# A change to a kernel

A Trainium2 kernel in raw Bass. Each change is traced through the code before it is run; then its result is given, and at the end why.

## The inputs

From the reference program:

~~~python
D_MODEL = 1024
BATCH = 1
SEQ = 256
DEPTH = 4
DEC_BATCH = 8
DEC_SEQ = 4
PAST_LEN = 1024
PAGE_SIZE = 128
N_MIXERS = 3
N_NSA = (DEPTH + 2) // 3
N_RWKV = (DEPTH + 1) // 3
N_HGRN = DEPTH // 3
D_FF = 4 * D_MODEL
D_PLE = 256
NORM_EPS = 1e-6
ROPE_THETA = 10000.0
NEG_INF = -1e30
NSA_HEADS = 16
NSA_KV_HEADS = 4
NSA_HEAD_DIM = D_MODEL // NSA_HEADS
NSA_GROUP = NSA_HEADS // NSA_KV_HEADS
NSA_KV_WIDTH = NSA_KV_HEADS * NSA_HEAD_DIM
NSA_IN_WIDTH = NSA_HEADS * NSA_HEAD_DIM + 6 * NSA_KV_WIDTH + 3 * NSA_HEADS
CMP_BLOCK = 32
CMP_HIDDEN = 4 * NSA_HEAD_DIM
SEL_BLOCK = 64
N_SELECT = 16
WINDOW = 512
NSA_Q_BLOCK = 16
FORCE_SCORE = 1e4
RWKV_HEAD_DIM = 64
RWKV_HEADS = D_MODEL // RWKV_HEAD_DIM
DECAY_LORA = 64
AAA_LORA = 64
GATE_LORA = 160
LNX_EPS = 64e-5
HGRN_EXPAND = 128
HGRN_HEADS = D_MODEL // HGRN_EXPAND
HGRN_HEAD_DIM = D_MODEL // HGRN_HEADS
HGRN_CHUNK = 32
kernel_name = 'hybrid_nsa_rwkv7_hgrn2_step'
~~~

The reference program's inputs, by name, type and shape:

~~~text
x_prompt: float32 [1, 256, 1024]
x_sample: float32 [8, 4, 1024]
cache_cmp: float32 [2, 80, 128, 2, 4, 64]
cache_slc: float32 [2, 80, 128, 2, 4, 64]
cache_win: float32 [2, 8, 512, 2, 4, 64]
state_rwkv_shift: float32 [1, 8, 1024]
state_rwkv_wkv: float32 [1, 8, 16, 64, 64]
state_hgrn: float32 [1, 8, 8, 128, 128]
page_table: int32 [8, 8]
p_prompt: float32 [4, 1, 256, 256]
p_sample: float32 [4, 8, 4, 256]
norm_mix: float32 [4, 1024]
norm_ffn: float32 [4, 1024]
w_up: float32 [4, 1024, 4096]
w_down: float32 [4, 4096, 1024]
w_ple: float32 [4, 256, 1024]
w_ple_gate: float32 [4, 1024, 1024]
nsa_w_in: float32 [2, 1024, 2608]
nsa_g_q: float32 [2, 64]
nsa_g_ks: float32 [2, 64]
nsa_g_kw: float32 [2, 64]
nsa_g_kc: float32 [2, 64]
nsa_cmp_pe: float32 [2, 2, 32, 64]
nsa_cmp_w1: float32 [2, 2, 2048, 256]
nsa_cmp_w2: float32 [2, 2, 256, 64]
nsa_w_out: float32 [2, 1024, 1024]
rwkv_mu: float32 [1, 6, 1024]
rwkv_w_r: float32 [1, 1024, 1024]
rwkv_w_k: float32 [1, 1024, 1024]
rwkv_w_v: float32 [1, 1024, 1024]
rwkv_w_o: float32 [1, 1024, 1024]
rwkv_w0: float32 [1, 1024]
rwkv_w1: float32 [1, 1024, 64]
rwkv_w2: float32 [1, 64, 1024]
rwkv_a0: float32 [1, 1024]
rwkv_a1: float32 [1, 1024, 64]
rwkv_a2: float32 [1, 64, 1024]
rwkv_g1: float32 [1, 1024, 160]
rwkv_g2: float32 [1, 160, 1024]
rwkv_k_k: float32 [1, 1024]
rwkv_k_a: float32 [1, 1024]
rwkv_r_k: float32 [1, 16, 64]
rwkv_lnx_w: float32 [1, 1024]
rwkv_lnx_b: float32 [1, 1024]
hgrn_w_in: float32 [1, 1024, 4096]
hgrn_gn: float32 [1, 128]
hgrn_w_o: float32 [1, 1024, 1024]
hgrn_lower_bounds: float32 [4, 1024]
~~~

## The kernel

This version passes the check below. Parts that the changes do not touch are left out, as marked.

~~~python
from contextlib import ExitStack, contextmanager
import numpy as np
import concourse.bass as bass
from concourse import mybir
F32 = mybir.dt.float32
F32R = mybir.dt.float32r
I32 = mybir.dt.int32
ALU = mybir.AluOpType
ACT = mybir.ActivationFunctionType
AX = mybir.AxisListType
P = 128
D = 1024
KT = D // P
SEQ = 256
DB, DT = 8, 4
NS = DB * DT
N = SEQ + NS
CH = 128
# ... lines 19 to 24 left out
HD = 64
NH = D // HD
KVH = 4
GQ = NH // KVH
PAST = 1024
PAGE = 128
NPG = PAST // PAGE
CB = 32
NCP = SEQ // CB
NCS = PAST // CB
CMPH = 256
# ... lines 36 to 43 left out
HB = 64
HLEVELS = 6
def shape_constants():
# ... lines 47 to 84 left out
    for ch in range(NCH):
# ... lines 86 to 108 left out
    slot = p // NCP
    c["slotmask"] = (slot[:, None] == np.arange(NH)[None, :]) * 1.0
    return {k: np.ascontiguousarray(v, dtype=np.float32) for k, v in c.items()}
def half_masks(c):
    return np.stack([c[n][:, :HB] + c[n][:, HB:] for n in ["ident"] + [f"lvl{lv}" for lv in range(HLEVELS)]], 1)
def columns(table):
    at, out = 0, {}
# ... lines 116 to 144 left out
class Steps:
    def __init__(self, eng, own):
        self.eng, self.own, self.n = eng, own, {}
    def __call__(self, ins, sem=None):
        sem = self.own if sem is None else sem
        self.n[id(sem)] = self.n.get(id(sem), 0) + 1
        ins.then_inc(sem, 1)
        self.eng.wait_ge(sem, self.n[id(sem)])
        return ins
NAMES = iter(range(10000))
@contextmanager
def Phase(nc, names):
    tag = next(NAMES)
    sems = {n: nc.alloc_semaphore(f"{n}_{tag}") for n in names.split()}
    with nc.Block(no_gpsimd_drain=True) as block:
        yield {"block": block, **sems}
    nc.clear_and_free_semaphores(list(sems.values()))
    nc.all_engine_barrier(sem_only=True)
def scratch(nc, name, shape, dt=F32):
    return nc.sbuf_tensor(f"{name}_{next(NAMES)}", shape, dt)
@contextmanager
def split_buffers(nc):
    with scratch(nc, "uh", [P, KT, N], F32R) as uh, scratch(nc, "ul", [P, KT, N], F32R) as ul, \
            scratch(nc, "parts", [P, NHIGH, 2, QW], F32R) as parts:
        yield uh, ul, parts
class Chip:
    def __init__(self, nc, dram, ctx):
        self.nc, self.dram = nc, dram
        sb = lambda name, shape: ctx.enter_context(nc.sbuf_tensor(name, shape, F32))
        self.h = sb("h", [P, KT, N])
        self.u = sb("u", [P, KT, N])
        self.ring = sb("ring", [P, SLOTS, QW])
        self.par = sb("par", [P, NPAR])
        self.cols, self.ncols = columns(shape_constants())
        self.const = sb("const", [P, self.ncols])
        self.bank = [ctx.enter_context(nc.psum_tensor(f"bank{b}", [P, 512], F32)) for b in range(8)]
        self.loaded = [ctx.enter_context(nc.semaphore(f"loaded{j}")) for j in range(SLOTS)]
# ... lines 182 to 187 stand in the diff
        return self.const[0:rows, at:at + w]
    def p(self, name, j=0, w=None):
        at, full = PARAMS[name]
        return self.par[:, at + j:at + j + (full if w is None else w)]
def load_quarter(ch, sp, q):
    if q < len(PLAN):
        w = PLAN[q][1]
        sp.dma_start(ch.ring[:, q % SLOTS, 0:w], ch.dram["wts"][q, :, 0:w]).then_inc(ch.loaded[q % SLOTS], 16)
# ... lines 196 to 201 left out
def ring(ch, q, w=QW):
    return ch.ring[:, q % SLOTS, 0:w]
def act_high(ch, act, first, t, hl, used, made):
# ... lines 205 to 208 left out
    act.activation(hl[:, t % depth, 0, :], ring(ch, first + t), ACT.Copy).then_inc(made, 1)
def dve_low(ch, dve, first, t, hl, made, split):
    at = t % hl.shape[1]
    dve.wait_ge(made, t + 1)
    dve.tensor_tensor(hl[:, at, 1, :], ring(ch, first + t), hl[:, at, 0, :].bitcast(F32), ALU.subtract).then_inc(split, 1)
# ... lines 214 to 218 left out
        mm = pe.matmul(out, wl, src_h(k), start=False, stop=(stop and k == 7))
    return mm
NORM = " squared summed mean rooted inverted normed cut_high cut_low"
def norm_squares(s, act, src, sq):
    for k in range(KT):
        act.activation(sq[:, k, :], src[:, k, :], ACT.Square).then_inc(s["squared"], 1)
# ... lines 225 to 227 left out
def norm_high(s, act, out, high):
    for k in range(KT):
        act.wait_ge(s["normed"], k + 1)
        act.activation(high[:, k, :], out[:, k, :], ACT.Copy).then_inc(s["cut_high"], 1)
# ... lines 232 to 234 left out
        mm = pe.matmul(ch.bank[0][:, 0:N], ch.c("ones"), sq[:, k, :], start=(k == 0), stop=(k == KT - 1))
# ... lines 236 to 239 left out
def norm_scale(ch, s, dve, src, out, r, gain):
# ... lines 241 to 243 left out
    for k in range(KT):
        if gain is None:
            ins = dve.tensor_tensor(out[:, k, :], src[:, k, :], r[:, :], ALU.mult)
        else:
            ins = dve.scalar_tensor_tensor(out[:, k, :], src[:, k, :], ch.p(gain, k, 1), r[:, :], ALU.mult, ALU.mult)
        ins.then_inc(s["normed"], 1)
# ... lines 250 to 253 left out
def first_highs(ch, s, act, first, hl, used, high_made, sq, rms, high):
    norm_squares(s, act, ch.h, sq)
    act_high(ch, act, first, 0, hl, used, high_made)
    norm_root(s, act, rms)
    norm_high(s, act, ch.u, high)
    for t in range(1, NHIGH):
        act_high(ch, act, first, t, hl, used, high_made)
# ... lines 261 to 267 left out
def norm_phase(ch, src, out, gain=None, parts=None):
# ... lines 269 to 291 left out
def tail_phase(ch, i):
# ... lines 293 to 296 left out
    with scratch(nc, "hidden_high", [P, DFF // P, N], F32R) as hh, scratch(nc, "hidden_low", [P, DFF // P, N], F32R) as hl, \
# ... lines 298 to 301 left out
        src, pw = ch.u, ch.u
# ... lines 303 to 312 left out
        with Phase(nc, "p_loaded p_high p_low src_high src_low high_made split used ple_done pw_copied evicted cut_high cut_low "
                       "squared summed_up total_done mean rooted inverted hidden hidden_low gated mixed added") as s:
            @s["block"].sync
            def _(sp):
                sp.dma_start(pT[:, :, :], ch.dram["ple"][i]).then_inc(s["p_loaded"], 16)
                refill(ch, sp, first, TAIL, s["split"])
            @s["block"].tensor
            def _(pe):
                bank = lambda e: ch.bank[e % STREAM_BANKS][:, 0:N]
                def room(e):
# ... lines 323 to 330 left out
                for n in range(OUT, PLE):
                    pe.wait_ge(s["split"], n + 1)
# ... lines 333 to 378 left out
            def _(act):
# ... lines 380 to 387 left out
                def cut(norm, t):
                    act.wait_ge(s["evicted"], (0, 40)[norm] + t + 1)
                    if norm:
                        act.activation(uh[:, t, :], ch.h[:, t, :], ACT.Copy).then_inc(s["cut_high"], 1)
                    else:
                        act.activation(uh[:, t, :], ch.h[:, t, :], ACT.Copy, scale=ch.p(gain, t, 1)).then_inc(s["cut_high"], 1)
                    if t == 0:
                        if norm:
                            act.wait_ge(s["total_done"], 1)
                        act.activation(total[:, :], ch.h[:, t, :], ACT.Square).then_inc(s["squared"], 1)
                    else:
                        if t >= 3:
                            act.wait_ge(s["summed_up"], (KT - 1) * norm + t - 2)
                        act.activation(sq[:, t % 2, :], ch.h[:, t, :], ACT.Square).then_inc(s["squared"], 1)
# ... lines 402 to 446 left out
            def _(dve):
                def low(n):
                    dve.wait_ge(s["high_made"], n + 1)
                    dve.tensor_tensor(parts[:, n % NHIGH, 1, :], ring(ch, first + n), parts[:, n % NHIGH, 0, :].bitcast(F32), ALU.subtract).then_inc(s["split"], 1)
# ... lines 451 to 453 left out
                def cut(norm, t):
                    dve.wait_ge(s["cut_high"], KT * norm + t + 1)
                    high = uh[:, t, :].bitcast(F32)
                    if norm:
                        dve.tensor_tensor(ul[:, t, :], ch.h[:, t, :], high, ALU.subtract).then_inc(s["cut_low"], 1)
                    else:
                        dve.scalar_tensor_tensor(ul[:, t, :], ch.h[:, t, :], ch.p(gain, t, 1), high, ALU.mult, ALU.subtract).then_inc(s["cut_low"], 1)
                    if t:
                        dve.wait_ge(s["squared"], KT * norm + t + 1)
                        dve.wait_ge(s["summed_up"], (KT - 1) * norm + t - 1)
                        dve.tensor_tensor(total[:, :], total[:, :], sq[:, t % 2, :], ALU.add).then_inc(s["summed_up"], 1)
# ... lines 465 to 536 left out
def hgrn_mixer(ch, i):
    nc, dram = ch.nc, ch.dram
    first = FIRST[f"h_in{i}"]
    with ExitStack() as ctx:
# ... lines 541 to 561 left out
                act.sem_inc(s["room"], 8)
# ... lines 563 to 612 left out
        with Phase(nc, "dve pool cleared logged scanned later earlier exped q_factors k_factors products picked") as s:
# ... lines 614 to 665 left out
            def _(pool):
# ... lines 667 to 671 left out
                def exponents(lv):
                    for t0, cnt, at in groups(lv):
                        half = 1 << lv
                        _, early, anchor = pairs(b, t0, cnt, half)
                        out = t2[:, :, at:at + cnt // 2].rearrange("p h (m f) -> p h m f", f=half)
                        pool.tensor_tensor(out, anchor.broadcast_to(tuple(early.shape)), early, ALU.subtract).then_inc(s["earlier"], 1)
# ... lines 678 to 731 left out
        with Phase(nc, "turned emptied") as s:
            jobs = [(src, dst, c, half) for src, dst in ((KD, ktok), (v, vtok)) for c in range(3) for half in range(2)]
            @s["block"].tensor
            def _(pe):
                for n, (src, dst, c, half) in enumerate(jobs):
                    if n >= 8:
                        pe.wait_ge(s["emptied"], n - 7)
                    rows = CH if c < 2 else NS
# ... lines 740 to 744 left out
            def _(act):
                for n, (src, dst, c, half) in enumerate(jobs):
                    rows = CH if c < 2 else NS
# ... lines 748 to 885 left out
def half_inverse(nc, ch, half, G, Lm, X, XT, T1, Lc):
# ... lines 887 to 889 left out
    rows = [slice(HB * b, HB * b + HB) for b in range(2)]
# ... lines 891 to 972 left out
def rwkv_mixer(ch, i):
    nc, dram = ch.nc, ch.dram
    first = FIRST[f"rkv{i}"]
    with ExitStack() as ctx:
# ... lines 977 to 985 left out
        with scratch(nc, "xh", [P, 2, KT, N], F32R) as xh, scratch(nc, "xl", [P, 2, KT, N], F32R) as xl, \
# ... lines 987 to 1000 left out
            def _(dve):
# ... lines 1002 to 1012 left out
                def cut(n, t):
                    dve.wait_ge(s["x_high"], 8 * n + t + 1)
                    x = (x1, x2)[n % 2][:, t, :]
                    dve.tensor_tensor(xl[:, n % 2, t, :], x, xh[:, n % 2, t, :].bitcast(F32), ALU.subtract).then_inc(s["x_low"], 1)
# ... lines 1017 to 1069 left out
            def _(act):
                act.sem_inc(s["room"], 8)
# ... lines 1072 to 1089 left out
                for n, dst in enumerate((w, a, g)):
                    for t in range(KT):
                        tt = 28 + 8 * n + t
                        act.wait_ge(s["done"], tt + 1)
                        src = ch.bank[tt % 8][:, 0:N]
# ... lines 1095 to 1169 left out
        for c in range(3):
            decode = c == 2
            T = NS if decode else CH
# ... lines 1173 to 1176 left out
            ident = ch.c("ident", T)[:, 0:T]
            head = lambda h: (h // 2, slice(HD * (h % 2), HD * (h % 2) + HD))
            if decode:
# ... lines 1180 to 1182 left out
                WY = Lm[0:2 * NS, :, :].rearrange("p a b -> p (a b)")
            with Phase(nc, "dve zeroed turned emptied paired masked loaded stored") as s:
# ... lines 1185 to 1195 left out
                def _(pe):
                    for n in range(6):
                        src, half = (a, k, v)[n // 2], n % 2
# ... lines 1199 to 1226 left out
                def _(dve):
# ... lines 1228 to 1230 left out
                    if decode:
# ... lines 1232 to 1234 left out
                        for h in range(NH):
                            m = h // 2
                            at = (m % 4) * 4 * T
                            src = ch.bank[2 * (h % 2) + m // 4][0:T, at:at + 4 * T].rearrange("p (j m t) -> p j m t", j=2, m=2)
# ... lines 1239 to 1313 left out
            par = lambda x, q: x[0:T, :].rearrange("p (m two d) -> p two m d", two=2, d=HD)[:, q, :, :]
            with Phase(nc, "dve wide_done gathered reduced scaled w_done w_copied u_done u_copied y_done y_copied s_done stored umasked added") as s:
# ... lines 1316 to 1367 left out
                def _(act):
                    if not decode:
                        act.wait_ge(s["w_done"], 1)
                        for q in range(2):
                            act.activation(par(W, q), ch.bank[q][0:T, :].rearrange("p (m d) -> p m d", d=HD), ACT.Copy).then_inc(s["w_copied"], 1)
                    act.wait_ge(s["u_done"], 1)
                    for q in range(2):
                        act.activation(U[0:T, 512 * q:512 * (q + 1)], ch.bank[2 + q][0:T, :], ACT.Copy).then_inc(s["u_copied"], 1)
                    act.wait_ge(s["y_done"], 1)
                    for q in range(2):
                        for f in range(2):
                            pp = slice(HD * q, HD * (q + 1))
                            act.activation(yT[pp, 4 * f:4 * f + 4, tok], ch.bank[4 + 2 * q + f][pp, 0:4 * T].rearrange("p (m t) -> p m t", m=4),
                                           ACT.Copy).then_inc(s["y_copied"], 1)
                    act.wait_ge(s["y_copied"], 4)
                @s["block"].vector
                def _(dve):
                    step = Steps(dve, s["dve"])
                    if decode:
                        for h in range(NH):
# ... lines 1388 to 1390 left out
                            dve.tensor_reduce(WY[:, hc(h)].unsqueeze(2), wide[h % 2].rearrange("p (b i) -> p i b", b=DB), AX.X, ALU.add).then_inc(s["reduced"], 1)
                        dve.wait_ge(s["w_done"], 1)
                        dve.wait_ge(s["reduced"], NH)
                        for q in range(2):
                            own = WY[NS:2 * NS, :].rearrange("p (m two d) -> p two m d", two=2, d=HD)[:, q, :, :]
                            step(dve.tensor_tensor(par(W, q), ch.bank[q][0:T, :].rearrange("p (m d) -> p m d", d=HD), own, ALU.add), s["w_copied"])
                        dve.wait_ge(s["u_copied"], 2)
                        for h in range(NH):
# ... lines 1399 to 1404 left out
                            for m in ([h // 2 - 1] if h % 2 and h > 1 else []) + ([h // 2] if h == NH - 1 else []):
# ... lines 1406 to 1409 left out
                                step(dve.tensor_tensor(S0[:, m, :, :], S0[:, m, :, :], ec[:, m, NCH:].unsqueeze(2).broadcast_to((P, DB, HD)), ALU.mult), s["added"])
# ... lines 1411 to 1420 left out
                def _(sp):
                    if decode:
                        for m in range(1, KT, 2):
                            sp.wait_ge(s["added"], m + 1)
                            sp.dma_start(dram["wkv_s"][:, m - 1:m + 1], S0[:, m - 1:m + 1]).then_inc(s["stored"], 16)
                        sp.wait_ge(s["stored"], 16 * KT // 2)
        halves = [slice(0, KT // 2), slice(KT // 2, KT)]
        with Phase(nc, "dve summed centred squared sum2 meaned logged rooted prod summed3") as s:
# ... lines 1429 to 1469 left out
                    dve.wait_ge(s["rooted"], f + 1)
                    step(dve.tensor_tensor(yT[:, half, :], yT[:, half, :], x2[:, half, :], ALU.mult))
                    step(dve.tensor_tensor(u[:, half, :], yT[:, half, :], v[:, half, :], ALU.add))
SCALE = HD ** -0.5
NBLK = DB * NCS + NCP
NORMED = 12
PAIRS = CB // 2
NCB = PAGE // CB
# ... lines 1478 to 1484 stand in the diff
OWN = KVH * NCP + 1
TINY = 1.1754944e-38
def cut(region, at, *shape):
    ap = region[:, at:at + int(np.prod(shape))]
    if len(shape) == 1:
        return ap
    names = "abcd"[:len(shape)]
    return ap.rearrange(f"p ({' '.join(names)}) -> p {' '.join(names)}", **dict(zip(names, shape)))
def load_pair(ch, sp, n_, dst, pt, bp):
    for b2 in range(2):
        b = 2 * bp + b2
        for j in range(NPG):
            page = sp.value_load(pt[0:1, b * NPG + j:b * NPG + j + 1], min_val=0, max_val=79)
            sp.dma_start(dst[:, b2, j, :].unsqueeze(1), ch.dram[f"slc{n_}"][bass.ds(page, 1), :, :].rearrange("a p c -> p a c")).then_inc(ch.pair_loaded[bp % 2], 16)
        sp.dma_start(dst[:, b2, NPG:, :], ch.dram[f"winT{n_}"][b]).then_inc(ch.pair_loaded[bp % 2], 16)
def load_cmp(ch, sp, n_, xp, pt, c, first=0, last=CPG):
    with sp.Fori(first // 4, last // 4) as g:
        for m in range(4):
            page = sp.value_load(pt[0:1, bass.ds(g * 4 + (c * CPG + m), 1)], min_val=0, max_val=79)
            src = ch.dram[f"cmp{n_}"][bass.ds(page, 1), :, :].rearrange("a p c -> p a c")
            sp.dma_start(xp[:, c % 2, bass.ds(g * 4 + m, 1), :], src).then_inc(ch.cmp_loaded[c % 2], 16)
def nsa_mixer(ch, i):
    nc, dram = ch.nc, ch.dram
    n_ = i // 3
    first = FIRST[f"nsa_in{i}"]
    nsa_before = ch.nsa_done
    with ExitStack() as ctx:
        sb = lambda name, shape, dt=F32: ctx.enter_context(scratch(nc, name, shape, dt))
        shared = sb("shared", [P, 2 * NT * 4 * P])
        q, qr = cut(shared, 0, KT, N), cut(shared, KT * N, KT, N)
        kv = cut(shared, 2 * KT * N, 12, N)
        spare = (2 * KT + 12) * N
        gl = sb("gl", [48, N])
        cmpT = sb("cmpT", [P, 4, NBLK])
# ... lines 1519 to 1531 stand in the diff
                sp.wait_ge(s["pt_loaded"], 16)
                for t in range(20):
                    sp.wait_ge(s["split"], t + 1)
# ... lines 1535 to 1540 stand in the diff
            @s["block"].tensor
            def _(pe):
                norm_sum(ch, s, pe, sq)
                pe.wait_ge(s["cut_low"], KT)
                for n in range(20):
                    pe.wait_ge(s["split"], n + 1)
                    pe.wait_ge(s["room"], n + 1)
                    pe_quarter(pe, n, parts, ch.bank[n % 8][:, 0:N], lambda k: uh[:, k, :], lambda k: ul[:, k, :]).then_inc(s["done"], 1)
                pe.wait_ge(s["gates_split"], 1)
                pe.wait_ge(s["room"], 21)
# ... lines 1551 to 1554 left out
                mm.then_inc(s["gates_done"], 1)
            @s["block"].scalar
            def _(act):
                act.sem_inc(s["room"], 8)
                first_highs(ch, s, act, first, parts, s["done"], s["high_made"], sq, rms, uh)
                for n in range(NHIGH, 20 + LAG):
                    if n < 20:
                        act_high(ch, act, first, n, parts, s["done"], s["high_made"])
                    elif n == 20:
                        wait_loaded(ch, act, first + 20)
                        act.wait_ge(s["done"], 17)
                        act.activation(parts[:, 20 % NHIGH, 0, 0:KT * 48], ring(ch, first + 20, KT * 48), ACT.Copy).then_inc(s["gates_high"], 1)
                    if n >= LAG:
                        t = n - LAG
                        act.wait_ge(s["done"], t + 1)
                        act.activation(q[:, t, :] if t < KT else kv[:, t - KT, :], ch.bank[t % 8][:, 0:N], ACT.Copy).then_inc(s["room"], 1)
                act.wait_ge(s["gates_done"], 1)
                act.activation(gl[:, :], ch.bank[4][0:48, 0:N], ACT.Sigmoid).then_inc(s["room"], 1)
                act.wait_ge(s["room"], 8 + 21)
            @s["block"].vector
            def _(dve):
# ... lines 1576 to 1605 stand in the diff
                    load_cmp(ch, sp, n_, xp, pt, c)
                sp.wait_ge(s["rotated"], NORMED)
                sp.dma_start(dram[f"rows{n_}"], kv[:, :, :]).then_inc(s["rows_out"], 16)
# ... lines 1609 to 1628 stand in the diff
                        if z == 0:
                            pe.wait_ge(ch.cmp_loaded[c % 2], 16 * CPG * (2 * nsa_before + c // 2 + 1))
                            if y >= 2:
                                pe.wait_ge(s["hid_made"], y - 1)
                        for m in range(4 * z, 4 * z + 4):
                            mh, j = m // 16, m % 16
                            mm = pe.matmul(ch.bank[y % 2][:, mh * CPG * PGC:(mh + 1) * CPG * PGC], wt(e, j, mh),
# ... lines 1636 to 1646 stand in the diff
                        pe.wait_ge(s["hid_made"], y + 1)
                        if y >= 2:
                            pe.wait_ge(s["copied"], y - 1)
                        for mh in range(2):
                            mm = pe.matmul(ch.bank[2 + y % 2][0:HD, 0:CPG * PGC], w2[:, y % 2, mh, :], hid[:, y % 2, mh, :], start=(mh == 0), stop=(mh == 1))
                        mm.then_inc(s["stored"], 1)
                    for t in range(NORMED):
                        if x == sum_slot(t):
# ... lines 1655 to 1662 left out
                            pe.matmul(ch.bank[7][:, 0:N], ch.c("rot"), qtile(t), start=True, stop=True).then_inc(s["turned"], 1)
            @s["block"].scalar
            def _(act):
                def square(t):
                    if t >= NSQ:
                        act.wait_ge(s["rotated"], t - NSQ + 1)
                    act.activation(sq[t % NSQ], qtile(t), ACT.Square).then_inc(s["squared"], 1)
                for t in range(NSQ):
# ... lines 1671 to 1681 stand in the diff
                        if y >= 2:
                            act.wait_ge(s["stored"], y - 1)
                        for mh in range(2):
                            ins = act.activation(hid[:, y % 2, mh, :], ch.bank[y % 2][:, mh * CPG * PGC:(mh + 1) * CPG * PGC],
                                                 ACT.Gelu_apprx_tanh, bias=bias[:, y % 2, mh:mh + 1])
                        ins.then_inc(s["hid_made"], 1)
                    for t in range(NORMED):
                        if x == sum_slot(t) + 1:
                            act.wait_ge(s["meaned"], t + 1)
                            act.activation(sq[t % NSQ], sq[t % NSQ], ACT.Sqrt).then_inc(s["rooted"], 1)
                        if t >= NSQ and x == sum_slot(t) - 4:
                            square(t)
# ... lines 1694 to 1708 stand in the diff
                        if x == sum_slot(t):
                            dve.wait_ge(s["summed"], t + 1)
                            dve.tensor_scalar(sq[j], ch.bank[6][:, 0:N], 1.0 / HD, EPS, ALU.mult, ALU.add).then_inc(s["meaned"], 1)
                        if x == sum_slot(t) + 2:
                            dve.wait_ge(s["rooted"], t + 1)
                            step(dve.reciprocal(sq[j], sq[j]), s["inverted"])
                            gain = f"{'gq' if t < KT else 'gks' if t < 10 else 'gkw'}{n_}"
                            dve.scalar_tensor_tensor(qtile(t), qtile(t), ch.p(gain), sq[j], ALU.mult, ALU.mult).then_inc(s["normed"], 1)
                        if x == turn_slot(t):
                            dve.wait_ge(s["turned"], t + 1)
                            dve.wait_ge(s["normed"], t + 1)
# ... lines 1720 to 1735 stand in the diff
                        dve.wait_ge(s["stored"], y + 1)
                        for g in range(KVH):
                            dst = cmpT[64 * (g % 2):64 * (g % 2) + 64, 2 * e + g // 2, c * CPG * NCB:(c + 1) * CPG * NCB]
                            src = ch.bank[2 + y % 2][0:HD, 0:CPG * PGC].rearrange("p (a g b) -> p a g b", g=KVH, b=NCB)[:, :, g, :]
                            ins = dve.tensor_copy(dst.rearrange("p (a b) -> p a b", b=NCB), src)
                        ins.then_inc(s["copied"], 1)
                dve.wait_ge(s["copied"], UNITS)
                dve.wait_ge(s["rotated"], NORMED)
        ch.nsa_done += 1
        early.close()
        kcn = sb("kcn", [P, 2, NBLK])
        vcs = sb("vcs", [NCS, DB, 2 * P])
        vbd = cut(shared, spare, KT, P)
# ... lines 1749 to 1753 left out
        raw = [sb("raw", [P, 2, NT, 4 * P]), cut(shared, 0, 2, NT, 4 * P)]
        grow = sb("grow", [P, DB // 2, 3])
        with ExitStack() as inner:
            isb = lambda name, shape: inner.enter_context(scratch(nc, name, shape))
            ksq, vcp, vrep, g48 = isb("ksq", [P, 2, NBLK]), isb("vcp", [NCP, 2 * P]), isb("vrep", [P, 2 * P]), isb("g48", [P, 4, 48])
            B = NBLK
            with Phase(nc, "dve built squared summed meaned rooted gates_t gates_c turned copied vcp_done vcp_c rep_done rows_done") as s:
                @s["block"].tensor
                def _(pe):
                    for c in range(3):
                        T = CH if c < 2 else NS
                        mm = pe.transpose(ch.bank[0][0:T, c * 48:(c + 1) * 48], gl[:, c * CH:c * CH + T], ch.c("ident", 48)[:, 0:48])
                    mm.then_inc(s["gates_t"], 1)
                    pe.wait_ge(s["squared"], 2)
                    for hp in range(2):
                        mm = pe.matmul(ch.bank[1 + hp][:, 0:B], ch.c("headsum"), ksq[:, hp, :], start=True, stop=True)
                    mm.then_inc(s["summed"], 1)
                    for hp in range(2):
                        mm = pe.transpose(ch.bank[3][0:NCP, hp * P:(hp + 1) * P], cmpT[:, 2 + hp, DB * NCS:B], ch.c("ident"))
# ... lines 1773 to 1779 left out
                    pe.matmul(ch.bank[5][:, 0:2 * P], ch.c("rep8", NCP), vcp[:, :], start=True, stop=True).then_inc(s["rep_done"], 1)
                    for n in range(4):
                        if n >= 2:
                            pe.wait_ge(s["copied"], n - 1)
                        for j in range(4):
                            b, hp = 2 * n + j // 2, j % 2
                            mm = pe.transpose(ch.bank[6 + n % 2][0:NCS, j * P:(j + 1) * P], cmpT[:, 2 + hp, b * NCS:(b + 1) * NCS], ch.c("ident"))
                        mm.then_inc(s["turned"], 1)
                    for n in range(4):
                        pe.wait_ge(s["copied"], 3 + n)
                        T = CH if n < 2 else NS
                        for j, t in enumerate((6, 7, 10, 11) if n < 3 else (8, 9)):
                            c = min(n, 2)
                            mm = pe.transpose(ch.bank[6 + n % 2][0:T, j * P:(j + 1) * P], kv[:, t, c * CH:c * CH + T], ch.c("ident"))
                        mm.then_inc(s["turned"], 1)
                @s["block"].scalar
                def _(act):
                    for hp in range(2):
                        act.activation(ksq[:, hp, :], cmpT[:, hp, :], ACT.Square).then_inc(s["squared"], 1)
                    for n in range(8):
                        act.wait_ge(s["turned"], n + 1)
                        bank = ch.bank[6 + n % 2]
                        if n < 4:
                            act.activation(vcs[:, 2 * n:2 * n + 2, :].rearrange("p b c -> p (b c)"), bank[0:NCS, :], ACT.Copy).then_inc(s["copied"], 1)
                        elif n < 7:
                            T = CH if n < 6 else NS
                            act.activation(vtok[0:T, n - 4, :, :].rearrange("p b c -> p (b c)"), bank[0:T, :], ACT.Copy).then_inc(s["copied"], 1)
                        else:
                            act.activation(wnew[:, :], bank[0:NS, 0:2 * P], ACT.Copy).then_inc(s["copied"], 1)
                    act.wait_ge(s["meaned"], 2)
                    for hp in range(2):
                        act.activation(ksq[:, hp, :], ksq[:, hp, :], ACT.Sqrt).then_inc(s["rooted"], 1)
                    act.wait_ge(s["copied"], 8)
# ... lines 1813 to 1848 left out
        with ExitStack() as inner:
# ... lines 1850 to 1857 left out
            with Phase(nc, "dve moved cs_done cshift cexp cp_done cpt_done cpt_copied s_done shifted exp_done scaled turned copied pv_done o_copied stored") as s:
                @s["block"].sync
                def _(sp):
                    load_pair(ch, sp, n_, raw[0], pt, 0)
                    for b in range(DB):
                        sp.dma_start(dram[f"win_out{n_}"][b, 0:WIN - DT, :], dram[f"win{n_}"][b, DT:WIN, :]).then_inc(s["stored"], 16)
                        sp.dma_start(dram[f"win_out{n_}"][b, WIN - DT:WIN, 0:256], wnew[DT * b:DT * (b + 1), :]).then_inc(s["stored"], 16)
                        sp.dma_start(dram[f"win_out{n_}"][b, WIN - DT:WIN, 256:512],
                                     vtok[DT * b:DT * (b + 1), 2, 2:4, :].rearrange("p a c -> p (a c)")).then_inc(s["stored"], 16)
                    sp.wait_ge(s["stored"], 48 * DB)
# ... lines 1868 to 1918 left out
                def _(act):
# ... lines 1920 to 1932 left out
                    for n, (c, t) in enumerate(jobs):
# ... lines 1934 to 1942 left out
                        for m in range(4):
                            act.activation(pr[:, n % 2, m, 0:K], pr[:, n % 2, m, 0:K], ACT.Exp, scale=SCALE,
                                           bias=hst[:, n % 2, 1, m:m + 1], accum_out=hst[:, n % 2, 2, m:m + 1]).then_inc(s["exp_done"], 1)
# ... lines 1946 to 1995 left out
        with ExitStack() as inner:
# ... lines 1997 to 2005 left out
            with Phase(nc, "dve cs_done win_done s_done s_free shifted exp_done pcs_done imp_done pt_done pt_copied pv_done combined o_turned o_copied") as s:
# ... lines 2007 to 2013 left out
                def _(pe):
# ... lines 2015 to 2021 left out
                    for bp in range(DB // 2):
# ... lines 2023 to 2045 left out
                        for j in range(4):
# ... lines 2047 to 2049 left out
                            for m in range(4 if j < 3 else 3):
                                src = (pw[:, m * P:(m + 1) * P] if j == 0 else ps[:, (4 * j - 4 + m) * P:(4 * j - 3 + m) * P] if j < 3
# ... lines 2052 to 2073 left out
                def _(act):
                    def out(bp):
                        act.wait_ge(s["o_turned"], bp + 1)
                        for hp in range(2):
                            for hh in range(2):
                                pp = slice(64 * hh, 64 * hh + 64)
                                src = ch.bank[6][pp, 256 + hp * P:256 + (hp + 1) * P].rearrange("p (b a s g t) -> p a s b g t", b=2, a=2, s=2, g=GQ)[:, hp, hh, :, :, :]
# ... lines 2081 to 2106 left out
                def _(dve):
                    step = Steps(dve, s["dve"])
                    bias = lambda j: step(dve.tensor_scalar(hs[:, 3 + j:4 + j], hs[:, j:j + 1], -SCALE, None, ALU.mult), s["shifted"])
# ... lines 2110 to 2154 left out
        ch = Chip(nc, dram, ctx)
# ... lines 2156 to 2178 left out
def slabs(w, tiles, width=P):
# ... lines 2180 to 2194 left out
def pack(i):
# ... lines 2196 to 2226 left out
    par = {}
# ... lines 2228 to 2230 left out
    for n in range(2):
        for a in ("gq", "gks", "gkw", "gkc"):
            par[f"{a}{n}"] = np.tile(i["nsa_g_" + a[1:]][n], 2)[:, None]
    par["mu"] = feat(i["rwkv_mu"][0])
    for a, b in (("w0", "w0"), ("a0", "a0"), ("kk", "k_k"), ("ka", "k_a"), ("lnw", "lnx_w"), ("lnb", "lnx_b")):
        par[a] = feat(i["rwkv_" + b][0])
# ... lines 2237 to 2268 left out
def split(y):
    y = y.transpose(2, 1, 0).reshape(N, -1)
    return y[:SEQ][None], y[SEQ:].reshape(DB, DT, -1)
def unpack(r):
    hp, hs = split(r["y"])
# ... lines 2274 to 2283 left out
def kernel(**inputs):
# ... lines 2285 to 2288 left out
    dram = {k: nc.dram_tensor("in_" + k, v.shape, mybir.dt.from_np(v.dtype), kind="ExternalInput").ap() for k, v in arrays.items()}
    for k, shape in OUTS.items():
        dram[k] = nc.dram_tensor("out_" + k, shape, F32, kind="ExternalOutput").ap()
# ... lines 2292 to 2294 left out
~~~

## The check

Each version is built for the chip and then run in the instruction-level simulator with its race detector on. The run must end, and the outputs must be finite and agree with the reference within bounds. A version can fail by a data race, a semaphore race, a deadlock, NaN or inf, wrong values, a read of memory that it has not written, or a refusal by the build. The simulator fills memory that was never written with NaN and refuses most reads of bytes that still belong to an earlier tile.

## Change 1, to the kernel above

~~~diff
--- before.py
+++ after.py
@@ -182,6 +182,7 @@
         self.cmp_loaded = [ctx.enter_context(nc.semaphore(f"cmp_loaded{j}")) for j in range(2)]
         self.pair_loaded = [ctx.enter_context(nc.semaphore(f"pair_loaded{j}")) for j in range(2)]
         self.w1_loaded = ctx.enter_context(nc.semaphore("w1_loaded"))
+        self.w1_rest_loaded = ctx.enter_context(nc.semaphore("w1_rest_loaded"))
         self.nsa_done = 0
     def c(self, name, rows=P):
         at, w = self.cols[name]
@@ -1478,7 +1479,7 @@
 PGC = KVH * NCB
 DPG = DB * NPG
 CPG = 16
-OWN_SLOTS = 16
+OWN_SLOTS = 8
 NSQ = 5
 NT = NPG + WIN // P
 W1_HERE = PAIRS - KT * N // CMPH
@@ -1519,13 +1520,17 @@
         pt = sb("pt", [1, DB * NPG], I32)
         qtile = lambda t: q[:, t, :] if t < KT else kv[:, t - 4 if t < 10 else t - 2, :]
         rtile = lambda t: qr[:, t, :] if t < KT else qtile(t)
+        own = cut(shared, spare, 2, PAIRS, OWN)
+        at = spare + 2 * PAIRS * OWN
+        w2, pe_rows = cut(shared, at, 2, 2, HD), cut(shared, at + 4 * HD, 2, PAIRS)
+        at += 4 * HD + 2 * PAIRS
         early = ExitStack()
         w1 = early.enter_context(scratch(nc, "w1", [P, (PAIRS + W1_HERE) * CMPH]))
         w1_rest = ch.u[:, :, :].rearrange("p k n -> p (k n)")
         front = ExitStack()
         uh, ul, parts = front.enter_context(split_buffers(nc))
         sq, rms = front.enter_context(scratch(nc, "squares", [P, KT, N])), front.enter_context(scratch(nc, "rms", [P, N]))
-        with Phase(nc, "done room pt_loaded high_made split gates_high gates_split gates_done" + NORM) as s:
+        with Phase(nc, "done room pt_loaded w2_loaded filled high_made split gates_high gates_split gates_done" + NORM) as s:
             @s["block"].sync
             def _(sp):
                 sp.dma_start(pt[:, :], dram["pages"]).then_inc(s["pt_loaded"], 16)
@@ -1535,6 +1540,8 @@
                     load_quarter(ch, sp, first + t + SLOTS)
                     if t == 8:
                         sp.dma_start(w1[:, 0:PAIRS * CMPH], dram["w1"][2 * n_]).then_inc(ch.w1_loaded, 16)
+                        sp.dma_start(pe_rows, dram["pe"][n_]).then_inc(s["w2_loaded"], 16)
+                        sp.dma_start(w2, dram["w2"][n_]).then_inc(s["w2_loaded"], 16)
                 sp.dma_start(w1[:, PAIRS * CMPH:], dram["w1"][2 * n_ + 1, :, 0:W1_HERE * CMPH]).then_inc(ch.w1_loaded, 16)
                 sp.wait_ge(s["gates_split"], 1)
                 load_quarter(ch, sp, first + 20 + SLOTS)
@@ -1576,30 +1583,38 @@
                 first_lows(ch, s, dve, first, parts, s["high_made"], s["split"], rms, f"nmix{i}", uh, ul)
                 for t in range(NHIGH, 20):
                     dve_low(ch, dve, first, t, parts, s["high_made"], s["split"])
+                    if t >= 16:
+                        e, hp = divmod(t - 16, 2)
+                        dve.wait_ge(s["room"], 8 + KT + 2 * e + hp + 1)
+                        for hh in range(2):
+                            g = 2 * hp + hh
+                            for par in range(2):
+                                src = kv[64 * hh:64 * hh + 64, 2 * e + hp, 0:SEQ].rearrange("p (b j f) -> p f j b", j=PAIRS, f=2)[:, par, :, :]
+                                dve.tensor_copy(own[64 * par:64 * par + 64, e, :, g * NCP:(g + 1) * NCP], src)
+                dve.wait_ge(s["w2_loaded"], 32)
+                dve.tensor_copy(own[:, :, :, OWN - 1:OWN], pe_rows.unsqueeze(3)).then_inc(s["filled"], 1)
                 dve.wait_ge(s["gates_high"], 1)
                 wt = ring(ch, first + 20, KT * 48)
                 dve.tensor_tensor(parts[:, 20 % NHIGH, 1, 0:KT * 48], wt, parts[:, 20 % NHIGH, 0, 0:KT * 48].bitcast(F32), ALU.subtract).then_inc(s["gates_split"], 1)
+                dve.wait_ge(s["filled"], 1)
         front.close()
         xp = early.enter_context(scratch(nc, "xp", [P, 2, CPG, 2 * PAIRS * PGC]))
-        own = cut(shared, spare, 2, PAIRS, OWN)
-        at = spare + 2 * PAIRS * OWN
         hid, hid_own = cut(shared, at, 2, 2, CPG * PGC), cut(shared, at + 4 * CPG * PGC, 2, 2, OWN - 1)
         at += 4 * CPG * PGC + 4 * (OWN - 1)
-        w2, pe_rows, bias = cut(shared, at, 2, 2, HD), cut(shared, at + 4 * HD, 2, PAIRS), cut(shared, at + 4 * HD + 2 * PAIRS, 2, 2)
-        at += 4 * HD + 2 * PAIRS + 4
+        bias = cut(shared, at, 2, 2)
+        at += 4
+        own_rows = early.enter_context(scratch(nc, "own_rows", [64 + OWN, CMPH]))
         sq = [cut(shared, at + j * N, N) for j in range(NSQ)]
         assert at + NSQ * N <= 2 * NT * 4 * P
         UNITS = 2 * (DPG // CPG)
         unit_start = lambda x: OWN_SLOTS + 8 * x
         sum_slot, turn_slot = (lambda t: 4 * t + 2), (lambda t: 4 * t + 12)
-        with Phase(nc, "dve w2_loaded rows_out filled own_made biased hid_own own_stored made hid_made stored copied "
+        with Phase(nc, "dve rows_out own_made own_moved own_turned biased hid_own own_stored made hid_made stored copied "
                    "squared summed meaned rooted inverted normed turned rotated sq_free") as s:
             @s["block"].sync
             def _(sp):
-                sp.dma_start(pe_rows, dram["pe"][n_]).then_inc(s["w2_loaded"], 16)
-                sp.dma_start(w2, dram["w2"][n_]).then_inc(s["w2_loaded"], 16)
+                sp.dma_start(w1_rest, dram["w1"][2 * n_ + 1, :, W1_HERE * CMPH:]).then_inc(ch.w1_rest_loaded, 16)
                 load_cmp(ch, sp, n_, xp, pt, 0, 0, CPG // 2)
-                sp.dma_start(w1_rest, dram["w1"][2 * n_ + 1, :, W1_HERE * CMPH:]).then_inc(ch.w1_loaded, 16)
                 load_cmp(ch, sp, n_, xp, pt, 1)
                 for c in range(2, DPG // CPG):
                     sp.wait_ge(s["made"], 2 * (c - 1))
@@ -1609,20 +1624,22 @@
                 sp.wait_ge(s["rows_out"], 16)
             @s["block"].tensor
             def _(pe):
-                def wt(e, j, mh):
+                def pair(e, j):
                     j += e * PAIRS
                     buf, j = (w1, j) if j < PAIRS + W1_HERE else (w1_rest, j - PAIRS - W1_HERE)
-                    return buf[:, (2 * j + mh) * P:(2 * j + mh + 1) * P]
-                pe.wait_ge(s["filled"], 1)
+                    return buf[:, j * CMPH:(j + 1) * CMPH]
+                wt = lambda e, j, mh: pair(e, j)[:, mh * P:(mh + 1) * P]
+                rows = [slice(64 * e, 64 * e + OWN) for e in range(2)]
+                pe.wait_ge(ch.w1_loaded, 32 * (nsa_before + 1))
                 for x in range(unit_start(UNITS) + 4):
                     if x < OWN_SLOTS:
                         for m in range(4 * x, 4 * x + 4):
-                            e, mh, j = m // 32, m // 16 % 2, m % 16
-                            if m % 32 == 0:
-                                pe.wait_ge(ch.w1_loaded, 16 * (3 * nsa_before + 2 * e + 1))
-                            mm = pe.matmul(ch.bank[4 + e][:, 64 * mh:64 * mh + OWN], wt(e, j, mh), own[:, e, j, :], start=(j == 0), stop=(j == 15))
-                            if m % 32 == 31:
-                                mm.then_inc(s["own_made"], 1)
+                            j, e = divmod(m, 2)
+                            if e and j == W1_HERE:
+                                pe.wait_ge(ch.w1_rest_loaded, 16 * (nsa_before + 1))
+                            mm = pe.matmul(ch.bank[4][rows[e], 0:CMPH], own[:, e, j, :], pair(e, j), start=(j == 0), stop=(j == 15))
+                        if x == OWN_SLOTS - 1:
+                            mm.then_inc(s["own_made"], 1)
                     elif x < unit_start(UNITS):
                         y, z = (x - OWN_SLOTS) // 8, (x - OWN_SLOTS) % 8
                         c, e = y // 2, y % 2
@@ -1636,11 +1653,18 @@
                                            xp[:, c % 2, :, (e * PAIRS + j) * PGC:(e * PAIRS + j + 1) * PGC], start=(j == 0), stop=(j == 15))
                         if z == 7:
                             mm.then_inc(s["made"], 1)
-                    if x == OWN_SLOTS + 5:
+                    if x == OWN_SLOTS + 2:
+                        pe.wait_ge(s["own_moved"], 2)
+                        for mh in range(2):
+                            for e in range(2):
+                                mm = pe.transpose(ch.bank[5 - e][:, 64 * mh:64 * mh + OWN], own_rows[rows[e], mh * P:(mh + 1) * P],
+                                                  ch.c("ident")[rows[e], rows[e]])
+                        mm.then_inc(s["own_turned"], 1)
+                    if x == OWN_SLOTS + 7:
                         pe.wait_ge(s["hid_own"], 2)
                         for e in range(2):
                             for mh in range(2):
-                                mm = pe.matmul(ch.bank[4 + e][0:HD, 128:128 + OWN - 1], w2[:, e, mh, :], hid_own[:, e, mh, :], start=(mh == 0), stop=(mh == 1))
+                                mm = pe.matmul(ch.bank[4][0:HD, 256 + 32 * e:256 + 32 * e + OWN - 1], w2[:, e, mh, :], hid_own[:, e, mh, :], start=(mh == 0), stop=(mh == 1))
                         mm.then_inc(s["own_stored"], 1)
                     if x > unit_start(1) and (x - OWN_SLOTS) % 8 == 3:
                         y = (x - OWN_SLOTS) // 8 - 1
@@ -1671,11 +1695,18 @@
                     square(t)
                 load_cmp(ch, act, n_, xp, pt, 0, CPG // 2, CPG)
                 for x in range(unit_start(UNITS) + 4):
-                    for e in range(2):
-                        if x == 8 * e + 9:
-                            act.wait_ge(s["biased"], e + 1)
-                            act.activation(hid_own[:, e, 0, :], ch.bank[4 + e][:, 0:OWN - 1], ACT.Gelu_apprx_tanh, bias=bias[:, e, 0:1])
-                            act.activation(hid_own[:, e, 1, :], ch.bank[4 + e][:, 64:64 + OWN - 1], ACT.Gelu_apprx_tanh, bias=bias[:, e, 1:2]).then_inc(s["hid_own"], 1)
+                    if x == OWN_SLOTS:
+                        act.wait_ge(s["own_made"], 1)
+                        for e in range(2):
+                            rows = slice(64 * e, 64 * e + OWN)
+                            act.activation(own_rows[rows, :], ch.bank[4][rows, 0:CMPH], ACT.Copy).then_inc(s["own_moved"], 1)
+                    if x == OWN_SLOTS + 4:
+                        act.wait_ge(s["biased"], 1)
+                        for e in range(2):
+                            for mh in range(2):
+                                ins = act.activation(hid_own[:, e, mh, :], ch.bank[5 - e][:, 64 * mh:64 * mh + OWN - 1],
+                                                     ACT.Gelu_apprx_tanh, bias=bias[:, e, mh:mh + 1])
+                            ins.then_inc(s["hid_own"], 1)
                     if x > unit_start(1) and (x - OWN_SLOTS) % 8 == 1:
                         y = (x - OWN_SLOTS) // 8 - 1
                         act.wait_ge(s["made"], y + 1)
@@ -1694,15 +1725,6 @@
             @s["block"].vector
             def _(dve):
                 step = Steps(dve, s["dve"])
-                for e in range(2):
-                    for hp in range(2):
-                        for hh in range(2):
-                            g = 2 * hp + hh
-                            for par in range(2):
-                                src = kv[64 * hh:64 * hh + 64, 2 * e + hp, 0:SEQ].rearrange("p (b j f) -> p f j b", j=PAIRS, f=2)[:, par, :, :]
-                                dve.tensor_copy(own[64 * par:64 * par + 64, e, :, g * NCP:(g + 1) * NCP], src)
-                dve.wait_ge(s["w2_loaded"], 32)
-                dve.tensor_copy(own[:, :, :, OWN - 1:OWN], pe_rows.unsqueeze(3)).then_inc(s["filled"], 1)
                 for x in range(unit_start(UNITS) + 5):
                     for t in range(NORMED):
                         j = t % NSQ
@@ -1720,16 +1742,16 @@
                             step(dve.tensor_tensor(sq[j], ch.bank[7][:, 0:N], ch.c("sin"), ALU.mult), s["sq_free"])
                             step(dve.tensor_tensor(rtile(t), qtile(t), ch.c("cos"), ALU.mult))
                             dve.tensor_tensor(rtile(t), rtile(t), sq[j], ALU.add).then_inc(s["rotated"], 1)
-                    for e in range(2):
-                        if x == 8 * e + 8:
-                            dve.wait_ge(s["own_made"], e + 1)
-                            dve.tensor_copy(bias[:, e, 0:1], ch.bank[4 + e][:, OWN - 1:OWN])
-                            dve.tensor_copy(bias[:, e, 1:2], ch.bank[4 + e][:, 64 + OWN - 1:64 + OWN]).then_inc(s["biased"], 1)
-                    if x == OWN_SLOTS + 6:
+                    if x == OWN_SLOTS + 3:
+                        dve.wait_ge(s["own_turned"], 1)
+                        for e in range(2):
+                            ins = dve.tensor_copy(bias[:, e, :], ch.bank[5 - e][:, 0:2 * 64].rearrange("p (m c) -> p m c", m=2)[:, :, OWN - 1])
+                        ins.then_inc(s["biased"], 1)
+                    if x == OWN_SLOTS + 8:
                         dve.wait_ge(s["own_stored"], 1)
                         for e in range(2):
                             for g in range(KVH):
-                                dve.tensor_copy(cmpT[64 * (g % 2):64 * (g % 2) + 64, 2 * e + g // 2, DB * NCS:], ch.bank[4 + e][0:HD, 128 + g * NCP:128 + (g + 1) * NCP])
+                                dve.tensor_copy(cmpT[64 * (g % 2):64 * (g % 2) + 64, 2 * e + g // 2, DB * NCS:], ch.bank[4][0:HD, 256 + 32 * e + g * NCP:256 + 32 * e + (g + 1) * NCP])
                     if x > unit_start(1) and (x - OWN_SLOTS) % 8 == 4:
                         y = (x - OWN_SLOTS) // 8 - 1
                         c, e = y // 2, y % 2
~~~

### Trace

1. Hunks in order.
 - Chip gains semaphore `w1_rest_loaded`.
 - `OWN_SLOTS` goes 16 to 8.
 - `own`, `w2` and `pe_rows` (cuts of `shared`) move before the first phase, which gains `w2_loaded filled`.
 - Sync issues the `pe_rows` and `w2` DMAs at t == 8.
 - Vector fills `own` during t = 16..19 and adds the bias column.
 - `hid` and `hid_own` are re-offset. A new tile `own_rows` [97, 256] appears.
 - `w1_rest` is loaded first, on its own semaphore.
 - The own matmuls swap operands: `own` is stationary and the weights move. Output goes to bank 4, rows 0:33 and 64:97.
 - New: a Scalar copy, four transposes into banks 5 and 4, one bias copy per e, Gelu at x = 12, second layer at x = 15, `cmpT` copy at x = 16.

2. Layout of `shared`. N = 288, so spare = 28*288 = 8064. OWN = 33, so `own` takes 2*16*33 = 1056, to 9120. `w2` takes 256, to 9376; `pe_rows` takes 32, to 9408. `hid` takes 1024 and `hid_own` 128, to 10560. `bias` ends at 10564 and five `sq` slots end at 12004. The limit is 2*12*512 = 12288. The early cuts lie beyond `kv`, which ends at 8064, so no first-phase write to q or kv overlaps them.

3. Does Vector read kv before Scalar writes it? Evacuation t raises `room` to 8+t+1. The tile read is kv[2e+hp], evacuated as t = KT+2e+hp, and the wait is `8 + KT + 2 * e + hp + 1`. For t = 16 this is 17 = 8+9, evacuation 8; for t = 19 it is 20, evacuation 11. The values match, and only Scalar increments `room`.

4. Can that wait deadlock? Vector blocks after split 17, so TensorE may reach done 17. Evacuation 8 sits in Scalar's iteration n = 8+LAG, after `act_high(8+LAG)`, whose wait is left out. LAG is also unprinted, but it can be bounded. `room` lets TensorE's tile n run only after evacuation n-8, in Scalar iteration n-8+LAG. If `parts` has depth NHIGH, the base order needs LAG at most NHIGH+7, since `act_high(n-8+LAG)` needs done n-7+LAG-NHIGH without tile n. The new wait needs done 9+LAG-NHIGH, at most 16 under that bound, and 17 are available. At 17, 18 and 19 both sides move by one. The n == 20 branch needs done 17, already reachable. The ring load for that iteration follows a split no later than those available, for any LAG near this range. No cycle shows.

5. Is `own` complete when TensorE reads it without `filled`? The column copy is preceded by `dve.wait_ge(s["w2_loaded"], 32)`, the full count of two DMAs, so no partial increment can satisfy it. Its increment is awaited by `dve.wait_ge(s["filled"], 1)` at the end of the block. VectorE is strict FIFO, so the earlier copies are covered too. The phase end then has an all-engine barrier. The `w2` bytes read later by TensorE are covered by the same wait, and both semaphores are awaited before the clear.

6. Weight semaphores. `w1_loaded` now gets two DMAs per mixer, and the wait is `32 * (nsa_before + 1)`: 32 then 64, full totals. The third DMA has its own semaphore, waited at `16 * (nsa_before + 1)`. W1_HERE = 16 - 2304//256 = 7. `pair(1, 6)` is block 22, the last in `w1`; `pair(1, 7)` is block 0 of `w1_rest`, read just after the wait at e = 1, j = 7. The last, j = 15, is block 8 of nine. Later unit matmuls follow on the same queue.

7. The own matmuls. m runs 0..31; divmod(m, 2) gives j = 0..15 and e alternating. Two groups are therefore open in bank 4 together. Does the second `start` wipe the first? The Trainium skill's PSUM page states that the zero region is the bank by the quadrants written. Rows 0:33 cover quadrants 0-1 and rows 64:97 cover quadrants 2-3. m = 0 clears the first pair and m = 1 the second; they never meet. Both use all 128 contraction rows, so only column tiles differ, which may share a bank. Start partition 64 with 33 columns is a legal tile position. The moving width of 256 fp32 is 1 KiB, inside the bank.

8. Move and transposes. Scalar at x = 8 waits `own_made` (last mm, x = 7; MATMULs complete in order) and writes both row ranges of `own_rows`, the only rows read later. TensorE at x = 10 waits `own_moved` 2, so bank 4 is free to overwrite. Inputs are [33, 128] at partitions 0 and 64, with the matching diagonal blocks of the identity; outputs are [128, 33].

9. Do different row tiles share a bank in flight? That would be a collision by the skill's PSUM page. `ch.bank[5 - e]` sends e = 0 to bank 5 and e = 1 to bank 4, so the two row tiles have separate banks. The older full-row writes to bank 4 finished before `own_moved`, and the next one, x = 15, waits on `hid_own`. Neighbouring unit, sum and rotation matmuls use banks 0/1, 6 and 7. This suspicion is gone.

10. Bias and Gelu. Vector at x = 11 reads columns 32 and 96 of each bank, i.e. the bias column for both mh, into `bias[:, e, :]`, shape [128, 2] on each side. Scalar at x = 12 waits `biased`, set on the second copy, so no two engines read banks 4/5 together. It reads 0:32 and 64:96. TensorE at x = 15 waits `hid_own` 2, after the last Scalar read of bank 4, and writes columns 256:288 and 288:320. Each e group finishes before the next start, and clearing bits leaves data. Vector at x = 16 reads those columns.

11. Slot order. The new edges are PE 7 to Act 8 to PE 10 to DVE 11 to Act 12 to PE 15 to DVE 16. Others nearby: DVE 10 needs PE 10's sum, issued after the transposes; Act 11 needs DVE 10; DVE 12 needs PE 12; Act 17 needs `made` from PE 15; PE 19 needs Act 17. Act's square(5) at x = 18 needs the rotation from DVE 12. All edges go forward. The last turn slot is 56 and loops end at 76, so all norm work fits.

12. Space. The growth is 1 KiB per partition for `own_rows`, beside `xp`'s 64 KiB; the total cannot be formed, since SLOTS, NPAR and constant widths are not printed. `own_rows` closes with `early`, so later phases do not carry it.

13. Weighing. The riskiest new accesses are the interleaved groups in bank 4 and the transposes from two row tiles. Disjoint quadrants close the former, and `ch.bank[5 - e]` with `pe.wait_ge(s["own_moved"], 2)` the latter. Leftover doubt is in unprinted LAG and the space total. The forecast is that the version passes.

Verdict before the run: it passes the check (chance of passing: 87 in 100).

### Result

The version passed the check. It also gave the right result on a Trainium2 chip.

## Why change 1 passed

A near version failed with a data race:

~~~text
PsumBankConflict: PSUM bank conflict (core 0): PE WRITE(bank5) and the earlier PE WRITE(bank5) both use PSUM bank 5, partitions 0-31, and nothing orders them: the earlier instruction is PE instruction #559 and engine PE is only synchronized with PE instructions through #546. PSUM collision: two Tensor Engine matmuls from different row tiles (stationary operands at SBUF partitions 0 and 64, tiling mode 64x128) write the same PSUM bank quadrant (partitions 0-127 and 0-127) without ordering. The PE array runs different row tiles of one tiling mode concurrently; on trn2 this is NRT error 1004 (PSUM_COLLISION) at 4 or more fp32 columns per matmul and silently wrong sums at 1-2 columns.
[cut]
~~~

From that version to this one:

~~~diff
--- before.py
+++ after.py
@@ -1658,5 +1658,5 @@
                         for mh in range(2):
                             for e in range(2):
-                                mm = pe.transpose(ch.bank[5][:, 64 * (2 * e + mh):64 * (2 * e + mh) + OWN], own_rows[rows[e], mh * P:(mh + 1) * P],
+                                mm = pe.transpose(ch.bank[5 - e][:, 64 * mh:64 * mh + OWN], own_rows[rows[e], mh * P:(mh + 1) * P],
                                                   ch.c("ident")[rows[e], rows[e]])
                         mm.then_inc(s["own_turned"], 1)
@@ -1705,5 +1705,5 @@
                         for e in range(2):
                             for mh in range(2):
-                                ins = act.activation(hid_own[:, e, mh, :], ch.bank[5][:, 64 * (2 * e + mh):64 * (2 * e + mh) + OWN - 1],
+                                ins = act.activation(hid_own[:, e, mh, :], ch.bank[5 - e][:, 64 * mh:64 * mh + OWN - 1],
                                                      ACT.Gelu_apprx_tanh, bias=bias[:, e, mh:mh + 1])
                             ins.then_inc(s["hid_own"], 1)
@@ -1745,5 +1745,7 @@
                     if x == OWN_SLOTS + 3:
                         dve.wait_ge(s["own_turned"], 1)
-                        dve.tensor_copy(bias, ch.bank[5][:, 0:4 * 64].rearrange("p (e m c) -> p e m c", e=2, m=2)[:, :, :, OWN - 1]).then_inc(s["biased"], 1)
+                        for e in range(2):
+                            ins = dve.tensor_copy(bias[:, e, :], ch.bank[5 - e][:, 0:2 * 64].rearrange("p (m c) -> p m c", m=2)[:, :, OWN - 1])
+                        ins.then_inc(s["biased"], 1)
                     if x == OWN_SLOTS + 8:
                         dve.wait_ge(s["own_stored"], 1)
~~~

The easiest place to break is the group of four transposes at `x == OWN_SLOTS + 2`. Their inputs are `own_rows[rows[e], ...]`, starting at partition 0 for e = 0 and 64 for e = 1, so they run on two row tiles of the PE array. The inner loop alternates `e`, and no wait stands between the transposes.

The rule is in the message and the Trainium skill's PSUM page, which agree: writes from different row tiles of one tiling mode may not meet unordered in one bank and quadrant, even at disjoint columns. `ch.bank[5 - e]` keeps the rule: e = 0 writes bank 5 and e = 1 writes bank 4. The two transposes left in each bank share a row tile. Bank 4 is free by then, since `pe.wait_ge(s["own_moved"], 2)` follows Scalar's copy out of it.

The near version sent all four to `ch.bank[5]` at columns `64 * (2 * e + mh)`. Its message names bank 5, stationary operands at partitions 0 and 64, and two PE writes that nothing orders. The other two differing places move the Gelu and bias reads to the matching bank, the bias copy becoming one copy per e.

The earlier matmuls, which share bank 4, use all 128 contraction rows and differ only in column tile, so this rule does not reach them.

The trace in hindsight. One count in step 4 is false. While Vector waits for evacuation 8, TensorE cannot reach done 17: tile 16 waits for `room` 17, which is the value that evacuation 8 itself brings, so 16 are available, not 17. The step's own bound needs at most 16, so its conclusion stands without the spare one. Step 9 decided the outcome: it asked whether different row tiles share a bank and closed that with `ch.bank[5 - e]` and `own_moved`; the first is the expression in which the near version differs. Recounted, the `shared` end of 12004 out of 12288, the `w1_loaded` totals 32 and 64, and bias columns 32 and 96 hold.

Step 4 rested on left-out lines (LAG and the wait inside `act_high`) and step 12 on a space total that could not be formed. The pass settles both for the build and simulator: no deadlock and no lack of space. The correct chip run is a separate observation.

To carry over: when a change feeds matmuls or transposes from operands at different start partitions of less than full height, check that unordered writes from different row tiles of one tiling mode go to different PSUM banks or quadrants; disjoint columns of one bank and quadrant are not enough.
